# A change to a kernel

A Trainium2 kernel in Tile. Each change is traced through the code before it is run; then its result is given, and at the end why.

## The inputs

From the reference program:

~~~python
D_MODEL = 1024
BATCH = 1
SEQ = 2048
DEPTH = 1
HEAD_DIM = 64
N_MIXERS = 4
GROUP_WIDTH = D_MODEL // N_MIXERS
GROUP_HEADS = GROUP_WIDTH // HEAD_DIM
CHUNK = 128
POOL_WINDOWS = (2, 4, 8, 16)
POOL_GROUPS = len(POOL_WINDOWS)
POOL_GROUP_DIM = GROUP_WIDTH // POOL_GROUPS
WINDOW = 128
SWA_Q_HEADS = GROUP_HEADS
SWA_KV_HEADS = 2
SWA_GROUP = SWA_Q_HEADS // SWA_KV_HEADS
SB_HEADS = GROUP_HEADS
SB_BLOCK = 128
N_BUCKETS = 32
MAX_DISTANCE = 128
D_FF = ((8 * D_MODEL // 3 + 255) // 256) * 256
EPS = 1e-6
IN_SIZES = (GROUP_WIDTH, GROUP_WIDTH, GROUP_WIDTH,
            GROUP_WIDTH, SWA_KV_HEADS * HEAD_DIM, SWA_KV_HEADS * HEAD_DIM,
            GROUP_WIDTH, GROUP_WIDTH, GROUP_WIDTH)
D_IN = sum(IN_SIZES)
kernel_name = "hybrid_parallel_headgroup_trunk"
_first_inputs = setup_inputs
_narrow_inputs = setup_inputs
~~~

The reference program's inputs, by name, type and shape:

~~~text
x: float32 [1, 2048, 1024]
w_in: float32 [1, 1024, 2048]
w_out: float32 [1, 1024, 1024]
sgu_w: float32 [1, 4, 128, 128]
sgu_b: float32 [1, 4, 128]
pool_w: float32 [1, 4, 64, 64]
pool_scale: float32 [1, 256]
swa_sinks: float32 [1, 4]
rel_bias: float32 [32, 4]
mix_out_gain: float32 [1, 1024]
norm_mix: float32 [1, 1024]
norm_ffn: float32 [1, 1024]
w_gate_up: float32 [1, 1024, 5632]
w_down: float32 [1, 2816, 1024]
norm_final: float32 [1024]
~~~

## The kernel

This version passes the check below.

~~~python
import math
from contextlib import ExitStack
import numpy as np
import concourse.bass as bass
import concourse.tile as tile
from concourse import mybir
F32 = mybir.dt.float32
F32R = mybir.dt.float32r
AF = mybir.ActivationFunctionType
ALU = mybir.AluOpType
PSUM = bass.MemoryType.PSUM
P = 128
T = 2048
D = 1024
KT = D // P
DFF = 2816
NF = DFF // P
HD = 64
CH = 512
NCH = T // CH
NB = T // P
SUB = 256
NS = T // SUB
EPS = 1e-6
NEG = -1e30
TCKW = dict(schedule_with_timeline_sim=True)
GELU_C = 2.0 * math.sqrt(2.0 / math.pi)
A_U, A_V, B_IN, C_Q, C_K, C_V, D_Q, D_K, D_V = 0, 256, 512, 768, 1024, 1152, 1280, 1536, 1792
def _t5_bucket(dist):
    df = np.maximum(dist, 1).astype(np.float32)
    large = 16 + (np.log(df / np.float32(16)) / np.float32(math.log(8.0)) * np.float32(16)).astype(np.int32)
    return np.where(dist < 16, dist, np.minimum(large, 31))
def _constants():
    c = {}
    c["ident"] = np.eye(P, dtype=np.float32)
    c["ones"] = np.ones((P, P), np.float32)
    c["stack"] = np.concatenate([np.eye(HD, dtype=np.float32)] * 2, 0)
    j = np.arange(384)
    dist = 255 - j
    inside = (dist >= 0) & (dist < P)
    b = _t5_bucket(np.clip(dist, 0, P - 1))
    oh = np.zeros((32, 384), np.float32)
    oh[b[inside], j[inside]] = 1.0
    c["onehot"] = oh
    c["outside"] = np.where(inside, 0.0, NEG).astype(np.float32)[None, :]
    win = np.array([2, 4, 8, 16])
    inv = np.zeros((P, 2), np.float32)
    head = np.zeros((P, 2, 16), np.float32)
    for g in range(4):
        rows = slice((g % 2) * HD, (g % 2) * HD + HD)
        inv[rows, g // 2] = 1.0 / win[g]
        head[rows, g // 2] = 1.0 / np.minimum(np.arange(16) + 1, win[g])
    c["inv"] = inv
    c["head"] = head
    return c
def _layout(inputs):
    f = {k: np.asarray(v, dtype=np.asarray(v).dtype) for k, v in inputs.items()}
    a = {}
    x = f["x"][0]
    a["x"] = x
    a["xT"] = x.T
    w = f["w_in"][0].reshape(KT, P, 2048).transpose(1, 0, 2)
    def cols(*ranges):
        return np.concatenate([w[:, :, lo:lo + n] for lo, n in ranges], 2)
    cm = [cols((o, P)) for o in (D_K, D_Q, B_IN, B_IN + P, D_K + P, D_Q + P, C_K, C_Q, C_Q + P)]
    a["w_cm"] = np.stack(cm, 0)
    a["w_v"] = cols((D_V, 256), (C_V, P))
    a["w_a"] = cols((A_U, 512))
    a["w_out"] = f["w_out"][0]
    gu = f["w_gate_up"][0].reshape(KT, P, 2, NF, P)
    a["w_gu"] = gu.transpose(3, 1, 2, 0, 4)
    a["w_down"] = f["w_down"][0]
    for n in ("norm_mix", "mix_out_gain"):
        a[n] = f[n][0].reshape(KT, P).T
    a["norm_ffn"] = f["norm_ffn"]
    a["norm_final"] = f["norm_final"][None, :]
    a["sgu_wT"] = f["sgu_w"][0].transpose(2, 0, 1)
    a["sgu_bT"] = f["sgu_b"][0].T
    a["pool_w"] = f["pool_w"][0]
    a["pool_scale"] = f["pool_scale"]
    a["swa_sinks"] = f["swa_sinks"]
    a["rel_bias"] = f["rel_bias"]
    for n, v in _constants().items():
        a["c_" + n] = v
    return {n: np.ascontiguousarray(v) for n, v in a.items()}
TB = 1024
NT = TB // P
KS = NCH + 1
ON_G = [(7, 1), (7, 3)]
MIX = 0.5
LEAD = 3
EARLY = False
def build(nc, tc, A):
    with ExitStack() as top:
        _build(nc, tc, A, top)
def _build(nc, tc, A, top):
    V, S, G = nc.vector, nc.scalar, nc.gpsimd
    def load(out, in_):
        nc.sync.dma_start(out, in_)
    const = top.enter_context(tc.tile_pool(name="const", bufs=1))
    dram = top.enter_context(tc.tile_pool(name="dram", bufs=1, space=bass.MemoryType.DRAM))
    yd = [dram.tile([SUB, D], F32, name=f"yd{s}") for s in range(NS)]
    vd = [dram.tile([CH, 256], F32, name=f"vd{c}") for c in range(NCH)]
    x2d = [dram.tile([CH, D], F32, name=f"x2d{c}") for c in range(NCH)]
    hn = [dram.tile([P, D], F32, name=f"hn{i}") for i in range(NB)]
    biasd = dram.tile([4, P, 384], F32, name="biasd")
    cd = [dram.tile([3, P, SUB], F32, name=f"cd{s}") for s in range(NS)]
    rbcd = [dram.tile([P, SUB], F32, name=f"rbcd{s}") for s in range(NS)]
    gmix = const.tile([P, KT], F32, name="gmix")
    load(gmix, A["norm_mix"])
    mhalf = const.tile([P, 16], F32, name="mhalf")
    G.memset(mhalf, -0.5)
    ident = const.tile([P, P], F32, name="ident")
    ones = const.tile([P, P], F32, name="ones")
    def rstd(out, ss, n, pool):
        k = ss.shape[-1]
        t = pool.tile([P, k], F32, name="rs_t", tag=f"rs{k}", bufs=2)
        V.tensor_scalar(t, ss, 1.0 / n, EPS, op0=ALU.mult, op1=ALU.add)
        G.tensor_tensor(out, t, mhalf[:, :k], op=ALU.pow)
    def normed(pool, x, g, out):
        ss = pool.tile([P, 1], F32, name="fss", tag="fss", bufs=2)
        S.activation(out, x, AF.Square, accum_out=ss)
        r = pool.tile([P, 1], F32, name="fr", tag="fr", bufs=2)
        rstd(r, ss, D, pool)
        V.scalar_tensor_tensor(out, x, r, g, op0=ALU.mult, op1=ALU.mult)
    psum = top.enter_context(tc.tile_pool(name="psum", bufs=2, space=PSUM))
    rx = const.tile([P, NB], F32, name="rx")
    with ExitStack() as ph1:
        c1 = ph1.enter_context(tc.tile_pool(name="c1", bufs=1, side="left"))
        sb = ph1.enter_context(tc.tile_pool(name="sb", bufs=2, side="left"))
        stack = c1.tile([P, HD], F32, name="stack")
        tfix = [c1.tile([P, CH + 1], F32, name=f"tfix{i}") for i in range(2)]
        for t in tfix:
            G.memset(t[:, CH:CH + 1], 1.0)
        tcount = [0]
        kstack = [c1.tile([P, KS, CH], F32R, name=f"kstack{h}") for h in range(2)]
        vstack = c1.tile([P, NB, 2, P], F32R, name="vstack")
        spare = []
        def raw_tile(shape, name):
            if spare and name == "wraw":
                tag, n = spare.pop(0)
                return sb.tile(shape, F32, name=name, tag=tag, bufs=n)
            return pp.tile(shape, F32, name=name, tag="raw", bufs=3)
        def stats(s):
            ss = pp.tile([P, 2], F32, name="ss")
            for i in range(2):
                b = 2 * s + i
                xt = raw_tile([P, D], "xt")
                load(xt, A["x"][b * P:(b + 1) * P, :])
                S.activation(xt, xt, AF.Square, accum_out=ss[:, i:i + 1])
            r = rx[:, 2 * s:2 * s + 2]
            rstd(r, ss, D, pp)
            bc = psum.tile([P, CH], F32, name="bc", tag="ms", bufs=1)
            for i in range(2):
                dg = pp.tile([P, P], F32, name="dg", tag="k1")
                V.tensor_scalar(dg, ident, rx[:, 2 * s + i:2 * s + i + 1], None, op0=ALU.mult)
                nc.tensor.matmul(bc[:, i * P:(i + 1) * P], ones, dg, start=True, stop=True)
            rbc = pp.tile([P, SUB], F32, name="rbc", tag="rbc", bufs=2)
            S.copy(rbc, bc[:, :SUB])
            load(rbcd[s], rbc)
            return rbc
        def stored_stats(s):
            rbc = pp.tile([P, SUB], F32, name="rbc", tag="rbc", bufs=2)
            load(rbc, rbcd[s])
            return rbc
        def make_h(s, on_v=()):
            tok = slice(s * SUB, (s + 1) * SUB)
            out = []
            for q in range(2):
                xr = raw_tile([P, 4, SUB], "xr")
                load(xr, A["xT"][q * CH:(q + 1) * CH, tok].rearrange("(k p) t -> p k t", p=P))
                h = pp.tile([P, 4, 2, SUB], F32R, name="h", tag="h", bufs=4)
                S.copy(h[:, :, 0], xr)
                (V if q in on_v else G).tensor_tensor(h[:, :, 1], xr, h[:, :, 0].bitcast(F32), op=ALU.subtract)
                out.append(h)
            return out
        def split_w(src, name, tag="w", bufs=4, eng=G, k0=0, step=KT):
            _, kt, n = src.shape
            w = (fa if tag == "wv" else pp).tile([P, 2, kt, n], F32R, name=name, tag=tag, bufs=bufs)
            per = min(kt, D // n, step)
            for k in range(0, kt, per):
                raw = raw_tile([P, per, n], "wraw")
                load(raw, src[:, k:k + per])
                g = gmix[:, k0 + k:k0 + k + per].rearrange("p (k o) -> p k o", o=1).broadcast_to([P, per, n])
                V.tensor_tensor(raw, raw, g, op=ALU.mult)
                S.copy(w[:, 0, k:k + per], raw)
                eng.tensor_tensor(w[:, 1, k:k + per], raw, w[:, 0, k:k + per].bitcast(F32), op=ALU.subtract)
            return w
        banks = ["mm", "mm", "z", "z", "tr", "tr"]
        def bank_of():
            return psum.tile([P, CH], F32, name="ps", tag=banks.pop(0) if banks else "mm")
        def proj_cm(h, w):
            ps = bank_of()
            o = ps[:, :SUB]
            for k in range(KT):
                hk = h[k // 4][:, k % 4]
                nc.tensor.matmul(o, w[:, 0, k], hk[:, 0], start=k == 0, stop=False)
                nc.tensor.matmul(o, w[:, 0, k], hk[:, 1], start=False, stop=False)
                nc.tensor.matmul(o, w[:, 1, k], hk[:, 0], start=False, stop=k == KT - 1)
            return o
        def proj_tm(h, w, n, i):
            ps = bank_of()
            o = ps[:, :n]
            t = slice(i * P, (i + 1) * P)
            for k in range(KT):
                hk = h[k // 4][:, k % 4, :, t]
                nc.tensor.matmul(o, hk[:, 0], w(k, 0), start=k == 0, stop=False)
                nc.tensor.matmul(o, hk[:, 0], w(k, 1), start=False, stop=False)
                nc.tensor.matmul(o, hk[:, 1], w(k, 0), start=False, stop=k == KT - 1)
            return o
        def scaled(ps, rbc):
            t = pp.tile([P, SUB], F32, name="sc", tag="k1")
            V.tensor_tensor(t, ps, rbc, op=ALU.mult)
            return t
        def dup_q(t, outs, cols):
            for h in range(2):
                q = outs[h]
                r = slice(h * HD, h * HD + HD)
                o = slice((1 - h) * HD, (1 - h) * HD + HD)
                S.copy(q[r, 0, cols], t[r])
                V.tensor_tensor(q[r, 1, cols], t[r], q[r, 0, cols].bitcast(F32), op=ALU.subtract)
                S.copy(q[o, :, cols], q[r, :, cols].bitcast(F32))
        def stack_k(t, outs):
            for h in range(2):
                r = slice(h * HD, h * HD + HD)
                o = slice((1 - h) * HD, (1 - h) * HD + HD)
                S.copy(outs[h][r], t[r])
                V.tensor_tensor(outs[h][o], t[r], outs[h][r].bitcast(F32), op=ALU.subtract)
        def put_v(b, src, scale=1.0):
            src = src.rearrange("p (h d) -> p h d", h=2)
            S.activation(vstack[:, b, :, 0:HD], src, AF.Copy, scale=scale)
            V.scalar_tensor_tensor(vstack[:, b, :, HD:P], src, scale, vstack[:, b, :, 0:HD].bitcast(F32),
                                   op0=ALU.mult, op1=ALU.subtract)
        def stick(c, pair, q):
            ysb = sb.tile([P, 4, 2, HD], F32, name="ysb", tag="ysb", bufs=1)
            acc = [None, None]
            carry = [[1.0] * 4 for _ in range(2)]
            def weights(h, j, i, out):
                n = P * (i + 1) if j == c else CH
                c0 = CH - n
                z = psum.tile([P, CH], F32, name="z", tag="z")
                qs = slice(i * P, (i + 1) * P)
                ks = kstack[h][:, (pair * NCH + j) % KS, :n]
                nc.tensor.matmul(z[:, :n], q[h][:, 0, qs], ks, start=True, stop=False)
                nc.tensor.matmul(z[:, :n], q[h][:, 1, qs], ks, start=False, stop=True)
                t = tfix[tcount[0] % 2]
                tcount[0] += 1
                S.activation(t[:, c0:CH], z[:, :n], AF.Sigmoid, scale=-0.125)
                spare_q = pair == 1 and c == NCH - 1 and i == 3
                w = sb.tile([P, CH], F32, name="s", tag="dq" if spare_q else "s", bufs=4 if spare_q else 6)
                S.activation(w[:, c0:], z[:, :n], AF.Sigmoid, scale=0.125)
                if j == c:
                    for tl, fill in ((t, 1.0), (w, 0.0)):
                        G.affine_select(out=tl[:, CH - P:CH], in_=tl[:, CH - P:CH], pattern=[[-1, P]],
                                        compare_op=ALU.is_gt, fill=fill, base=0, channel_multiplier=1)
                pr = sb.tile([P, CH + 1], F32, name="pr", tag="pr", bufs=2)
                V.tensor_tensor_scan(pr[:, c0:][:, ::-1], t[:, c0:][:, ::-1], t[:, c0:][:, ::-1],
                                     carry[h][i], op0=ALU.mult, op1=ALU.bypass)
                if j > 0:
                    carry[h][i] = sb.tile([P, 1], F32, name="cr", tag="cr", bufs=12)
                    S.copy(carry[h][i], pr[:, c0:c0 + 1])
                (G if (4 * pair + c, i) in ON_G else V).tensor_tensor(w[:, c0:], w[:, c0:], pr[:, c0 + 1:], op=ALU.mult)
                out.append(w)
            def turn(h, j, kb, wq):
                lo = kb if j == c else 0
                r = slice(lo * P, CH)
                tr = psum.tile([P, CH], F32, name="tr", tag="tr")
                for i in range(lo, 4):
                    col = (3 - i + kb) * P if j == c else kb * P
                    nc.tensor.transpose(tr[:, i * P:(i + 1) * P], wq[i][:, col:col + P], ident)
                wt = sb.tile([P, 2, CH], F32R, name="wt", tag="wt", bufs=2)
                S.copy(wt[:, 0, r], tr[:, r])
                V.tensor_tensor(wt[:, 1, r], tr[:, r], wt[:, 0, r].bitcast(F32), op=ALU.subtract)
                return h, j, kb, r, wt
            def values(h, j, kb, r, wt):
                vs = vstack[:, 4 * j + kb, h, :]
                first = j == c and kb == 0
                if first:
                    acc[h] = psum.tile([P, CH], F32, name="acc", tag="acc", bufs=1)
                nc.tensor.matmul(acc[h][:, r], vs, wt[:, 0, r], start=first, stop=False)
                nc.tensor.matmul(acc[h][:, r], vs, wt[:, 1, r], start=False, stop=j == 0 and kb == 3)
                if j == 0 and kb == 3:
                    finish(h)
            def finish(h):
                accs = sb.tile([P, CH], F32, name="accs", tag="accs", bufs=1)
                S.copy(accs, acc[h])
                yp = psum.tile([P, CH], F32, name="yp", tag="acc", bufs=1)
                for i in range(4):
                    nc.tensor.matmul(yp[:, i * HD:(i + 1) * HD], accs[:, i * P:(i + 1) * P], stack,
                                     start=True, stop=True)
                S.copy(ysb[:, :, h, :], yp[:, :4 * HD].rearrange("p (i d) -> p i d", d=HD))
            groups = [(h, j) for h in range(2) for j in range(c, -1, -1)]
            prev, late = None, None
            for g in groups + [None]:
                wq = []
                for i in range(4):
                    if g:
                        weights(*g, i, wq)
                        yield 0.45
                    if prev:
                        now = turn(*prev[0], i, prev[1])
                        yield 0.45
                        if late:
                            values(*late)
                            yield 0.45
                        late = now
                prev = (g, wq)
            values(*late)
            col = 768 + pair * P
            for i in range(2):
                load(yd[2 * c + i][:, col:col + P].rearrange("(b p) d -> p b d", p=P),
                     ysb[:, 2 * i:2 * i + 2].rearrange("p b h d -> p b (h d)"))
        def store_y(s, lo, hi, tile_):
            load(yd[s][:, lo:hi].rearrange("(b p) d -> p b d", p=P), tile_)
        def make_bias():
            work = raw_tile([P, D], "bwork")
            oh, rb, lh, om = work[:32, :384], work[:32, 896:900], work[:32, 768:896], work[:, 384:768]
            load(rb, A["rel_bias"])
            load(oh, A["c_onehot"])
            load(om, A["c_outside"].broadcast_to([P, 384]))
            for h in range(4):
                V.tensor_copy(lh, rb[:, h:h + 1].broadcast_to([32, P]))
                bp = psum.tile([P, CH], F32, name="bp", tag="ms", bufs=1)
                nc.tensor.matmul(bp[:, :384], lh, oh, start=True, stop=True)
                bs = raw_tile([P, 384], "bs")
                V.tensor_tensor(bs, bp[:, :384], om, op=ALU.add)
                load(biasd[h], bs)
        def mixer_c():
            sinks = fa.tile([P, 4], F32, name="sinks", bufs=1)
            load(sinks, A["swa_sinks"].broadcast_to([P, 4]))
            block = fa.tile([P, 24 * 256], F32, name="block", tag="wv", bufs=1)
            bias = block[:, 0:4 * 256].rearrange("p (h k) -> p h k", h=4)
            lgs = [block[:, (4 + 8 * i) * 256:(12 + 8 * i) * 256].rearrange("p (i h k) -> p i h k", i=2, h=4)
                   for i in range(2)]
            block_et = block[:, 20 * 256:22 * 256].rearrange("p (h k) -> p h k", h=2)
            block_cv = block[:, 22 * 256:22 * 256 + 3 * P].rearrange("p (b d) -> p b d", b=3)
            ck = fa.tile([P, 2, P + SUB], F32R, name="ck", tag="v", bufs=1)
            for h in range(4):
                flat = biasd[h].rearrange("p j -> (p j)")
                load(bias[:, h, :], flat[127:127 + P * 383].rearrange("(p j) -> p j", j=383)[:, :256])
            def bank(name):
                tag, n = {"z": (("mm", 2), ("z", 2)), "trc": (("ms", 1), ("tr", 2)),
                          "o": (("mm", 2), ("acc", 1))}[name][len(att)]
                return psum.tile([P, CH], F32, name=name, tag=tag, bufs=n)
            def both_halves(rows):
                n, w = rows.shape
                return rows.rearrange("(o d) t -> o d t", o=1).broadcast_to([2, n, w])
            last_ck = [ck]
            def keys(s):
                prev = last_ck[0]
                ck = att[0].tile([P, 2, P + SUB], F32R, name="ck", tag="ck") if att else prev
                last_ck[0] = ck
                if s > 0:
                    V.tensor_copy(ck[:, :, 0:P], prev[:, :, SUB:].bitcast(F32))
                kr = (att or [fa])[0].tile([P, 2, SUB], F32, name="kr", tag="ga")
                for g in range(2):
                    load(kr[:, g], both_halves(cd[s][0, g * HD:(g + 1) * HD, :]))
                S.copy(ck[:, :, P:], kr)
                V.tensor_tensor(ck[HD:, :, P:], kr[HD:], ck[HD:, :, P:].bitcast(F32), op=ALU.subtract)
                return ck
            def queries(s, g):
                pool = (att or [fa])[0]
                qr = pool.tile([P, 2, SUB], F32, name="qr", tag="ga")
                for hd in range(2):
                    load(qr[:, hd], both_halves(cd[s][1 + g, hd * HD:(hd + 1) * HD, :]))
                if att:
                    q = pool.tile([P, 2, 2, SUB], F32R, name="cq", tag="gb")
                    S.copy(q[:, :, 0], qr)
                    G.tensor_tensor(q[:, :, 1], qr, q[:, :, 0].bitcast(F32), op=ALU.subtract)
                    return [q[:, hd] for hd in range(2)]
                q = []
                for hd in range(2):
                    q.append(pool.tile([P, 2, SUB], F32R, name="cq", tag="gb"))
                    S.copy(q[hd][:, 0], qr[:, hd])
                    G.tensor_tensor(q[hd][:, 1], qr[:, hd], q[hd][:, 0].bitcast(F32), op=ALU.subtract)
                return q
            def swa(s):
                ck = keys(s)
                lg = lgs[s % 2]
                for g in range(2):
                    q = queries(s, g)
                    for i in range(2):
                        lo = P if s == 0 and i == 0 else 0
                        z = bank("z")
                        zv = z.rearrange("p (h k) -> p h k", h=2)
                        for hd in range(2):
                            for u in range(2):
                                nc.tensor.matmul(zv[:, hd, lo:], q[hd][:, u, i * P:(i + 1) * P],
                                                 ck[:, g, i * P + lo:i * P + 256], start=u == 0, stop=u == 1)
                        V.scalar_tensor_tensor(lg[:, i, 2 * g:2 * g + 2, lo:], zv[:, :, lo:], 0.125,
                                               bias[:, 2 * g:2 * g + 2, lo:], op0=ALU.mult, op1=ALU.add)
                        if lo:
                            V.memset(lg[:, i, 2 * g:2 * g + 2, :lo], NEG)
                        yield 0.5
                yield 0.0
                cv, ets = block_cv, [block_et] * 4
                if att:
                    cv = att[0].tile([P, 3, P], F32, name="cv", tag="cv")
                    ets = [att[0].tile([P, 2, 256], F32, name="et", tag="et") for _ in range(4)]
                if s > 0:
                    load(cv[:, 0, :], vd[(s - 1) // 2][(1 - s % 2) * SUB + P:(1 - s % 2) * SUB + 2 * P, P:])
                load(cv[:, 1:3, :], vd[s // 2][(s % 2) * SUB:(s % 2 + 1) * SUB, P:].rearrange("(b p) d -> p b d", p=P))
                nm = fa.tile([P, 2, 4], F32, name="nm", tag="nm")
                V.tensor_reduce(nm, lg, axis=mybir.AxisListType.X, op=ALU.max)
                sk = sinks.rearrange("p (o h) -> p o h", o=1).broadcast_to([P, 2, 4])
                V.tensor_tensor(nm, nm, sk, op=ALU.max)
                es = fa.tile([P, 2, 4], F32, name="es", tag="es")
                V.tensor_tensor(es, sk, nm, op=ALU.subtract)
                V.tensor_scalar(nm, nm, -1.0, None, op0=ALU.mult)
                S.activation(es, es, AF.Exp)
                su = fa.tile([P, 2, 4], F32, name="su", tag="su")
                for i in range(2):
                    for hd in range(4):
                        S.activation(lg[:, i, hd, :], lg[:, i, hd, :], AF.Exp, bias=nm[:, i, hd:hd + 1],
                                     accum_out=su[:, i, hd:hd + 1])
                V.tensor_tensor(su, su, es, op=ALU.add)
                V.reciprocal(su, su)
                for i in range(2):
                    b = 2 * s + i
                    blocks = [1] if b == 0 else [0, 1]
                    r = slice(blocks[0] * P, 256)
                    o = bank("o")
                    for g in range(2):
                        tr = bank("trc")
                        et = ets[2 * i + g]
                        trv = tr.rearrange("p (h k) -> p h k", h=2)
                        for hd in range(2):
                            for u in blocks:
                                nc.tensor.transpose(trv[:, hd, u * P:(u + 1) * P],
                                                    lg[:, i, 2 * g + hd, u * P:(u + 1) * P], ident)
                        S.copy(et[:, :, r], trv[:, :, r])
                        yield 0.45
                        for hd in range(2):
                            for u in blocks:
                                nc.tensor.matmul(o[:, (2 * g + hd) * HD:(2 * g + hd + 1) * HD],
                                                 et[:, hd, u * P:(u + 1) * P], cv[:, i + u, g * HD:(g + 1) * HD],
                                                 start=u == blocks[0], stop=u == 1)
                        yield 0.45
                    ob = o[:, :256].rearrange("p (h d) -> p h d", h=4)
                    sb_ = su[:, i, :].rearrange("p (h o) -> p h o", o=1).broadcast_to([P, 4, HD])
                    V.tensor_tensor(lg[:, i, 0].rearrange("p (h d) -> p h d", h=4), ob, sb_, op=ALU.mult)
                store_y(s, 512, 768, lg[:, :, 0])
            return swa
        def mixer_a():
            sgw = pp.tile([P, 4, P], F32, name="sgw", tag="cw", bufs=1)
            load(sgw, A["sgu_wT"])
            G.affine_select(out=sgw, in_=sgw, pattern=[[0, 4], [1, P]], compare_op=ALU.is_ge, fill=0.0, base=0,
                            channel_multiplier=-1)
            sgb = pp.tile([P, 4], F32, name="sgb", bufs=1)
            load(sgb, A["sgu_bT"])
            def gelu(ps, r):
                xs = fa.tile([P, 512], F32, name="xs", tag="ga")
                S.activation(xs, ps, AF.Copy, scale=r)
                q = fa.tile([P, 512], F32, name="gq", tag="gb")
                S.activation(q, ps, AF.Square, scale=r)
                V.tensor_scalar(q, q, 0.044715, 1.0, op0=ALU.mult, op1=ALU.add)
                V.tensor_tensor(q, q, xs, op=ALU.mult)
                S.activation(q, q, AF.Sigmoid, scale=GELU_C)
                G.tensor_tensor(q, q, xs, op=ALU.mult)
                return q
            def sgu(s, h, w):
                u = pp.tile([P, 2, 256], F32, name="u", tag="u", bufs=1)
                v = fa.tile([P, 2, 256], F32, name="v", tag="v", bufs=1)
                for i in range(2):
                    ps = proj_tm(h, w, 512, i)
                    yield 5.2
                    g = gelu(ps, rx[:, 2 * s + i:2 * s + i + 1])
                    V.tensor_copy(u[:, i, :], g[:, 0:256])
                    gv = g[:, 256:].rearrange("p (h d) -> p h d", h=4)
                    mu = pp.tile([P, 4], F32, name="mu", tag="mu")
                    V.tensor_reduce(mu, gv, axis=mybir.AxisListType.X, op=ALU.add)
                    V.tensor_scalar(mu, mu, -1.0 / HD, None, op0=ALU.mult)
                    mb = mu.rearrange("p (h o) -> p h o", o=1).broadcast_to([P, 4, HD])
                    V.tensor_tensor(gv, gv, mb, op=ALU.add)
                    sq = pp.tile([P, 256], F32, name="sq", tag="k1")
                    G.tensor_tensor(sq, g[:, 256:], g[:, 256:], op=ALU.mult)
                    vs = pp.tile([P, 4], F32, name="vs", tag="vs")
                    V.tensor_reduce(vs, sq.rearrange("p (h d) -> p h d", h=4), axis=mybir.AxisListType.X, op=ALU.add)
                    rv = pp.tile([P, 4], F32, name="rv", tag="rv")
                    rstd(rv, vs, HD, pp)
                    rb = rv.rearrange("p (h o) -> p h o", o=1).broadcast_to([P, 4, HD])
                    V.tensor_tensor(v[:, i, :].rearrange("p (h d) -> p h d", h=4), gv, rb, op=ALU.mult)
                yield 0.0
                for hd in range(4):
                    r = slice(hd * HD, (hd + 1) * HD)
                    m = psum.tile([P, CH], F32, name="m", tag="ms", bufs=1)
                    mv = m[:, :P].rearrange("p (i d) -> p i d", i=2)
                    nc.tensor.matmul(mv, sgw[:, hd, :], v[:, :, r], start=True, stop=True)
                    V.scalar_tensor_tensor(u[:, :, r], mv, sgb[:, hd:hd + 1], u[:, :, r], op0=ALU.add, op1=ALU.mult)
                store_y(s, 0, 256, u)
            return sgu
        def mixer_b():
            cw = pp.tile([P, 4, P], F32, name="cw", tag="cw", bufs=1)
            poolw, pscale = cw[:, 0:2], cw[:, 2:4]
            V.memset(poolw, 0.0)
            for g in range(4):
                r = slice((g % 2) * HD, (g % 2) * HD + HD)
                load(poolw[r, g // 2, r], A["pool_w"][g])
            load(pscale.rearrange("p t d -> p (t d)"), A["pool_scale"].broadcast_to([P, 256]))
            pinv = pp.tile([P, 2], F32, name="pinv", bufs=1)
            load(pinv, A["c_inv"])
            phead = pp.tile([P, 2, 16], F32, name="phead", bufs=1)
            load(phead, A["c_head"])
            hist = [pp.tile([P, 16], F32, name=f"hist{t}", bufs=1) for t in range(2)]
            for t in range(2):
                V.memset(hist[t], 0.0)
            def pool(s, h, ws, rbc):
                yb = pp.tile([P, 2, 256], F32, name="yb", tag="u", bufs=1)
                W = SUB + 16
                for t in range(2):
                    ps = proj_cm(h, ws[t])
                    yield 2.6
                    xs = fa.tile([P, W], F32, name="pxs", tag="ga")
                    V.tensor_copy(xs[:, 0:16], hist[t])
                    V.tensor_tensor(xs[:, 16:], ps, rbc, op=ALU.mult)
                    if s < NS - 1:
                        V.tensor_copy(hist[t], xs[:, SUB:])
                    cur = xs
                    sums = []
                    for step in ([1, 2] if t == 0 else [1, 2, 4, 8]):
                        nx = fa.tile([P, W], F32, name="pnx", tag="v" if step == 4 else "gb", bufs=1 if step == 4 else 2)
                        lo = 2 * step - 1
                        V.tensor_tensor(nx[:, lo:], cur[:, lo:], cur[:, lo - step:W - step], op=ALU.add)
                        sums.append(nx)
                        cur = nx
                    pl = pp.tile([P, SUB], F32, name="pl", tag="k1")
                    for half, sm in ((0, sums[-2]), (1, sums[-1])):
                        r = slice(half * HD, half * HD + HD)
                        V.scalar_tensor_tensor(pl[r], sm[r, 16:], pinv[r, t:t + 1], xs[r, 16:],
                                               op0=ALU.mult, op1=ALU.subtract)
                        if s == 0:
                            V.tensor_tensor(pl[r, :16], sm[r, 16:32], phead[r, t, :], op=ALU.mult)
                            V.tensor_tensor(pl[r, :16], pl[r, :16], xs[r, 16:32], op=ALU.subtract)
                    o = psum.tile([P, CH], F32, name="po", tag="ms", bufs=1)
                    for i in range(2):
                        nc.tensor.matmul(o[:, i * P:(i + 1) * P], pl[:, i * P:(i + 1) * P], poolw[:, t, :],
                                         start=True, stop=True)
                    sc = pscale[:, t].rearrange("p (o d) -> p o d", o=1).broadcast_to([P, 2, P])
                    V.tensor_tensor(yb[:, :, t * P:(t + 1) * P], o[:, :SUB].rearrange("p (i d) -> p i d", i=2), sc,
                                    op=ALU.mult)
                store_y(s, 256, 512, yb)
            return pool
        def load_wo():
            gout = ring.tile([P, KT], F32, name="gout", bufs=1)
            load(gout, A["mix_out_gain"])
            for k in range(KT):
                raw = ring.tile([P, D], F32, name="oraw", tag="raw", bufs=2)
                load(raw, A["w_out"][k * P:(k + 1) * P, :])
                w = ring.tile([P, 2, D], F32R, name="wo", tag="w")
                S.activation(w[:, 0], raw, AF.Copy, scale=gout[:, k:k + 1])
                V.scalar_tensor_tensor(w[:, 1], raw, gout[:, k:k + 1], w[:, 0].bitcast(F32),
                                       op0=ALU.mult, op1=ALU.subtract)
                wo.append(w)
                yield
        def split_T(src, dst, banks):
            for half in range(2):
                tag, n = banks[half]
                tr = psum.tile([P, CH], F32, name="ytr", tag=tag, bufs=n)
                for k in range(4):
                    kk = half * 4 + k
                    nc.tensor.transpose(tr[:, k * P:(k + 1) * P], src[:, kk * P:(kk + 1) * P], ident)
                trv = tr.rearrange("p (k t) -> p k t", k=4)
                S.copy(dst[half][:, :, 0, :], trv)
                V.tensor_tensor(dst[half][:, :, 1, :], trv, dst[half][:, :, 0, :].bitcast(F32), op=ALU.subtract)
        def fill_h(x, hT, i, b, banks):
            load(x, hn[b])
            split_T(x, halves(hT, i), banks)
        def halves(hT, i):
            return [hT[:, half * 4:half * 4 + 4, :, i * P:(i + 1) * P] for half in range(2)]
        def out_proj(op, wo, gffn):
            def prepare(b):
                y = op.tile([P, D], F32, name="y", tag="y")
                load(y, yd[b // 2][(b % 2) * P:(b % 2 + 1) * P, :])
                xr = op.tile([P, D], F32, name="xres", tag="xres")
                load(xr, A["x"][b * P:(b + 1) * P, :])
                ss = op.tile([P, 4], F32, name="oss", tag="oss")
                for m in range(4):
                    junk = fa.tile([P, 256], F32, name="junk", tag="vt", bufs=1)
                    S.activation(junk, y[:, m * 256:(m + 1) * 256], AF.Square, accum_out=ss[:, m:m + 1])
                r = op.tile([P, 4], F32, name="orr", tag="orr")
                rstd(r, ss, 256, op)
                for m in range(4):
                    V.tensor_scalar(y[:, m * 256:(m + 1) * 256], y[:, m * 256:(m + 1) * 256], r[:, m:m + 1], None,
                                    op0=ALU.mult)
                yT = [op.tile([P, 4, 2, P], F32R, name="yT", tag="yT", bufs=3) for _ in range(2)]
                split_T(y, yT, (("ms", 1), ("ms", 1)))
                return y, xr, yT
            def finish(b, y, xr):
                load(x2d[b // 4][(b % 4) * P:(b % 4 + 1) * P, :], xr)
                if b < TB // P:
                    normed(op, xr, gffn, y)
                    load(hn[b], y)
            yield -NS
            ready = prepare(0)
            for b in range(NB):
                y, xr, yT = ready
                if b + 1 < NB:
                    if (b + 1) % 2 == 0:
                        yield (b + 1) // 2 - NS
                    ready = prepare(b + 1)
                    yield 0.9
                for half in range(2):
                    cs = slice(half * CH, (half + 1) * CH)
                    ps = psum.tile([P, CH], F32, name="ops", tag="mm")
                    for k in range(KT):
                        yk = yT[k // 4][:, k % 4]
                        nc.tensor.matmul(ps, yk[:, 0, :], wo[k][:, 0, cs], start=k == 0, stop=False)
                        nc.tensor.matmul(ps, yk[:, 0, :], wo[k][:, 1, cs], start=False, stop=False)
                        nc.tensor.matmul(ps, yk[:, 1, :], wo[k][:, 0, cs], start=False, stop=k == KT - 1)
                    V.tensor_tensor(xr[:, cs], ps, xr[:, cs], op=ALU.add)
                    yield 5.5
                finish(b, y, xr)
        def new_q():
            return [sb.tile([P, 2, CH], F32R, name="dq", tag="dq", bufs=4) for _ in range(2)]
        def merge(main, fill, ratio):
            due = 0.0
            for cost in main:
                due += cost * ratio
                while due > 0:
                    got = next(fill, None)
                    if got is None:
                        due = -1e9
                    else:
                        due -= got
        def tokens(s):
            return slice(s * SUB, (s + 1) * SUB), slice((s % 2) * SUB, (s % 2 + 1) * SUB)
        fps = ExitStack()
        fas = ExitStack()
        fa = fas.enter_context(tc.tile_pool(name="feeda", bufs=2, side="right", reuse_waits="tile"))
        pp = fps.enter_context(tc.tile_pool(name="feed", bufs=2, side="right", reuse_waits="tile"))
        q, vts = {}, {}
        done, alone, projected = [0], [0], [0]
        att = []
        def attend(swa):
            late = iter(())
            for s in range(NS):
                while projected[0] <= s:
                    yield 0.1
                now = swa(s)
                for cost in now:
                    yield cost
                    if cost == 0.0:
                        break
                yield from late
                done[0] = s
                late = now
            yield from late
            done[0] = NS
        def keys_queries(n, s, h, rbc, w_k, w_q):
            half = slice((s % 2) * SUB, (s % 2 + 1) * SUB)
            stack_k(scaled(proj_cm(h, w_k), rbc), [k[:, n % KS, half] for k in kstack])
            yield 2.6
            dup_q(scaled(proj_cm(h, w_q), rbc), q[n], half)
            yield 2.6
        def feed():
            yield ("chunk", 0)
            spare.extend([("dq", 4)] * 4 + [("wt", 2)] * 2)
            hs = {0: make_h(0, (1,))}
            w_k = split_w(A["w_cm"][0], "w_k", eng=V, step=4)
            w_q = split_w(A["w_cm"][1], "w_q", eng=V)
            load(ident, A["c_ident"])
            load(ones, A["c_ones"])
            rbcs = {0: stats(0)}
            w_v = split_w(A["w_v"], "w_v", "wv", 1)
            w_b = [split_w(A["w_cm"][2 + t], f"w_b{t}", eng=V) for t in range(2)]
            spare.clear()
            load(stack, A["c_stack"])
            q[0] = new_q()
            pool = mixer_b()
            for s in range(NS):
                c = s // 2
                half = slice((s % 2) * SUB, (s % 2 + 1) * SUB)
                if s % 2 == 0 and c > 0:
                    yield ("chunk", c)
                    q[c] = new_q()
                hs[(s + 1) % NS] = make_h((s + 1) % NS)
                yield 0.5
                h = hs.pop(s) if s else hs.pop(0)
                rbc = rbcs.pop(s)
                yield from keys_queries(c, s, h, rbc, w_k, w_q)
                if s + 1 < NS:
                    rbcs[s + 1] = stats(s + 1)
                if s == NS - 1:
                    w_k1 = split_w(A["w_cm"][4], "w_k")
                    w_q1 = split_w(A["w_cm"][5], "w_q")
                vt = fa.tile([P, 2, 256], F32, name="vt", tag="vt", bufs=1)
                for i in range(2):
                    ps = proj_tm(h, lambda k, u: w_v[:, u, k], 384, i)
                    r = rx[:, 2 * s + i:2 * s + i + 1]
                    put_v(2 * s + i, ps[:, 0:P], r)
                    S.activation(vt[:, i, :], ps[:, P:], AF.Copy, scale=r)
                    yield 3.9
                load(vd[c][half, :].rearrange("(b p) d -> p b d", p=P), vt)
                if s == NS - 1:
                    w_a = [split_w(A["w_a"][:, 0:6], "w_a", "wv", 1)]
                yield from pool(s, h, w_b, rbc)
                if s == 3:
                    make_bias()
            w_a.append(split_w(A["w_a"][:, 6:8], "w_a", k0=6))
            w_c = [split_w(A["w_cm"][6], "w_c")]
            sgu = mixer_a()
            def wa(k, u):
                return w_a[k // 6][:, u, k % 6]
            def load_v(c):
                vts[c] = fa.tile([P, 4, P], F32, name="vt", tag="vt", bufs=1)
                load(vts[c], vd[c][:, 0:P].rearrange("(b p) d -> p b d", p=P))
            late = [iter(())]
            def gate(s):
                now = sgu(s, hs[s], wa)
                for cost in now:
                    yield cost
                    if cost == 0.0:
                        break
                yield from late[0]
                late[0] = now
            yield ("chunk", NCH)
            q[NCH] = new_q()
            hs[1] = make_h(1)
            yield 0.5
            load_v(0)
            yield from keys_queries(NCH, 0, hs[0], stored_stats(0), w_k1, w_q1)
            yield from keys_queries(NCH, 1, hs[1], stored_stats(1), w_k1, w_q1)
            for s in range(2):
                yield from gate(s)
                hs.pop(s)
                hs[s + 2] = make_h(s + 2)
                yield 0.5
            for s in (2, 3):
                yield from gate(s)
            for c in range(1, NCH):
                yield ("chunk", NCH + c)
                q[NCH + c] = new_q()
                load_v(c)
                for s in (2 * c, 2 * c + 1):
                    yield from keys_queries(NCH + c, s, hs.pop(s), stored_stats(s), w_k1, w_q1)
                    n = (s + 2) % NS
                    hs[n] = make_h(n)
                    yield 0.5
                if c + 1 < NCH:
                    for s in (2 * c + 2, 2 * c + 3):
                        yield from gate(s)
            yield from late[0]
            yield ("chunk", 2 * NCH)
            w_c += [split_w(A["w_cm"][6 + g], "w_c") for g in (1, 2)]
            sw.append(attend(mixer_c()))
            for s in range(NS):
                h = hs.pop(s)
                rbc = stored_stats(s)
                for g in range(3):
                    if g < 2:
                        st = pp.tile([P, g + 1, SUB], F32, name="st", tag=("k1", "u")[g], bufs=2 - g)
                    V.tensor_tensor(st[:, max(g - 1, 0)], proj_cm(h, w_c[g]), rbc, op=ALU.mult)
                    yield 2.6
                    if g != 1:
                        load(cd[s][g - g // 2:g + 1].rearrange("g p t -> p g t"), st)
                    for _ in range({4: 3, 5: 3, 6: 3}.get(s, 0) if not alone[0] else 0):
                        cost = next(sw[0])
                        if cost:
                            yield cost
                projected[0] = s + 1
                if s + 2 < NS:
                    hs[s + 2] = make_h(s + 2)
                    yield 0.5
        sw = []
        source = feed()
        reached = [0]
        def upto(limit):
            while reached[0] < limit:
                got = next(source, None)
                if got is None:
                    return
                if isinstance(got, tuple):
                    reached[0] = got[1]
                else:
                    yield got
        ratios = (38 / 10.8, 38 / 21.6, 38 / 32.4, 52 / 43.2, 31 / 10.8, 31 / 21.6, 1.0, 1.0)
        for n in range(2 * NCH):
            c, pair = n % NCH, n // NCH
            for _ in upto(n + 1):
                pass
            if pair:
                for i in range(4):
                    put_v(4 * c + i, vts[c][:, i, :])
            merge(stick(c, pair, q[n]), upto(n + 2 if n < 6 else 99), ratios[n])
        ph1.close()
        alone[0] = 1
        ring = top.enter_context(tc.tile_pool(name="ring", bufs=8, side="left", reuse_waits="tile"))
        deep = ExitStack()
        wo = []
        rows = load_wo()
        if EARLY:
            for _ in rows:
                pass
        for _ in upto(99):
            next(rows, None)
            for _ in range(LEAD):
                next(sw[0])
        for _ in rows:
            pass
        fps.close()
        att.append(deep.enter_context(tc.tile_pool(name="attend", bufs=2, side="left", reuse_waits="tile")))
        with tc.tile_pool(name="ph3", bufs=2, side="right", reuse_waits="tile") as p3:
            gf = att[0].tile([P, D], F32, name="gf", bufs=1)
            load(gf, A["norm_ffn"].broadcast_to([P, D]))
            hT = None
            todo = list(range(NT))
            def attended(cost):
                while cost > 0:
                    got = next(sw[0], None)
                    if got is None:
                        return False
                    cost -= got
                return True
            for cost in out_proj(p3, wo, gf):
                if cost < 0.0:
                    need = int(cost) + NS + 1
                    while done[0] < need:
                        next(sw[0], None)
                    continue
                if hT is None and not attended(cost * MIX):
                    deep.close()
                    fh = top.enter_context(tc.tile_pool(name="fh", bufs=1, side="left", reuse_waits="tile"))
                    hT = fh.tile([P, KT, 2, TB], F32R, name="hT", tag="hT")
                    gffn = fh.tile([P, D], F32, name="gffn", tag="g")
                    load(gffn, A["norm_ffn"].broadcast_to([P, D]))
                    hx = fa.tile([P, 6, D], F32, name="hx", tag="wv", bufs=1)
                elif hT is not None and todo and cost > 1:
                    i = todo.pop(0)
                    fill_h(hx[:, i % 6], hT, i, i, (("z", 2), ("z", 2)))
            for i in todo:
                fill_h(hx[:, i % 6], hT, i, i, (("z", 2), ("z", 2)))
        fas.close()
    with ExitStack() as ph4:
        fp = ph4.enter_context(tc.tile_pool(name="fp", bufs=2, side="right", reuse_waits="tile"))
        def fsplit(src):
            raw = ring.tile([P, D], F32, name="fraw", tag="raw", bufs=2)
            load(raw, src)
            w = ring.tile([P, 2, D], F32R, name="fw", tag="w")
            S.copy(w[:, 0], raw)
            G.tensor_tensor(w[:, 1], raw, w[:, 0].bitcast(F32), op=ALU.subtract)
            return w
        def row_rstd(x):
            ss = fp.tile([P, 2], F32, name="fss", tag="fss")
            junk = fp.tile([P, CH], F32, name="junk", tag="sg")
            for half in range(2):
                S.activation(junk, x[:, half * CH:(half + 1) * CH], AF.Square, accum_out=ss[:, half:half + 1])
            V.tensor_tensor(ss[:, 0:1], ss[:, 0:1], ss[:, 1:2], op=ALU.add)
            r = fp.tile([P, 1], F32, name="fr", tag="fr")
            rstd(r, ss[:, 0:1], D, fp)
            return r
        def next_x(i):
            b = NT + i
            rows = x2d[b // 4][(b % 4) * P:(b % 4 + 1) * P, :]
            x = fp.tile([P, D], F32, name="h2", tag="h2")
            load(x, rows)
            r = row_rstd(x)
            V.scalar_tensor_tensor(x, x, r, gffn, op0=ALU.mult, op1=ALU.mult)
            load(hn[b], x)
        for blk in range(T // TB):
            xa = []
            acts = []
            for f in range(NF):
                ws = [fsplit(A["w_gu"][f, :, u].rearrange("p k m -> p (k m)")) for u in range(2)]
                pss = [[psum.tile([P, CH], F32, name="gu", tag=("mm", "z")[u]) for _ in range(2)] for u in range(2)]
                def gate_up(u, ns):
                    for k in range(KT):
                        sl = slice(k * P, (k + 1) * P)
                        for wi, hi in ((0, 0), (0, 1), (1, 0)):
                            for n in ns:
                                nc.tensor.matmul(pss[u][n], ws[u][:, wi, sl], hT[:, k, hi, n * CH:(n + 1) * CH],
                                                 start=k == 0 and wi == 0 and hi == 0, stop=k == KT - 1 and wi == 1)
                if f == 0 or f == NF - 1 and blk == 0:
                    for n in range(2):
                        for u in range(2):
                            gate_up(u, (n,))
                else:
                    for u in range(2):
                        gate_up(u, (0, 1))
                if f == 0:
                    for b in range(blk * NT, (blk + 1) * NT):
                        x = fp.tile([P, D], F32, name="xa", tag="xa", bufs=NT)
                        load(x, x2d[b // 4][(b % 4) * P:(b % 4 + 1) * P, :])
                        xa.append(x)
                if blk == 0 and 0 < f <= NT:
                    next_x(f - 1)
                a = [fp.tile([P, 2, CH], F32R, name="act", tag="act", bufs=5) for _ in range(2)]
                for n in range(2):
                    sg = fp.tile([P, CH], F32, name="sg", tag="sg")
                    S.activation(sg, pss[0][n], AF.Sigmoid)
                    V.tensor_tensor(sg, pss[0][n], sg, op=ALU.mult)
                    V.tensor_tensor(sg, pss[1][n], sg, op=ALU.mult)
                    S.copy(a[n][:, 0], sg)
                    V.tensor_tensor(a[n][:, 1], sg, a[n][:, 0].bitcast(F32), op=ALU.subtract)
                acts.append((a, fsplit(A["w_down"][f * P:(f + 1) * P, :])))
                if len(acts) == 2 or f == NF - 1:
                    for i in range(NT):
                        t = slice((i % 4) * P, (i % 4 + 1) * P)
                        for n in range(2):
                            cs = slice(n * CH, (n + 1) * CH)
                            ps = psum.tile([P, CH], F32, name="dn", tag="tr")
                            m = [(a[i // 4][:, ai, t], w[:, wi, cs]) for a, w in acts
                                 for ai, wi in ((0, 0), (0, 1), (1, 0))]
                            for j, (l, r) in enumerate(m):
                                nc.tensor.matmul(ps, l, r, start=j == 0, stop=j == len(m) - 1)
                            V.tensor_tensor(xa[i][:, cs], ps, xa[i][:, cs], op=ALU.add)
                        if f == NF - 1 and blk == 0:
                            x = fp.tile([P, D], F32, name="h2", tag="h2")
                            fill_h(x, hT, i, NT + i, (("acc", 1), ("ms", 1)))
                    acts = []
            if blk == 0:
                gfin = fh.tile([P, D], F32, name="gfin", tag="g")
                load(gfin, A["norm_final"].broadcast_to([P, D]))
            for i in range(NT):
                r = row_rstd(xa[i])
                V.scalar_tensor_tensor(xa[i], xa[i], r, gfin, op0=ALU.mult, op1=ALU.mult)
                load(A["out"][blk * TB + i * P:blk * TB + (i + 1) * P, :], xa[i])
def kernel(**inputs):
    import concourse.bacc as bacc
    from concourse.bass_utils import run_bass_kernel_spmd
    arrays = _layout(inputs)
    nc = bacc.Bacc("TRN2", target_bir_lowering=False, num_devices=1)
    A = {n: nc.dram_tensor("in_" + n, v.shape, mybir.dt.from_np(v.dtype), kind="ExternalInput").ap()
         for n, v in arrays.items()}
    A["out"] = nc.dram_tensor("out_0", (T, D), F32, kind="ExternalOutput").ap()
    with tile.TileContext(nc, **TCKW) as tc:
        build(nc, tc, A)
    r = run_bass_kernel_spmd(nc, [{"in_" + n: v for n, v in arrays.items()}], core_ids=[0])
    return r.results[0]["out_0"].reshape(1, T, D)
~~~

## The check

Each version is built for the chip and then run in the instruction-level simulator with its race detector on. The run must end, and the outputs must be finite and agree with the reference within bounds. A version can fail by a data race, a semaphore race, a deadlock, NaN or inf, wrong values, a read of memory that it has not written, or a refusal by the build. The simulator fills memory that was never written with NaN and refuses most reads of bytes that still belong to an earlier tile. Tile gives a tile its slot at its first write; tiles of one tag take their slots in the order in which the code first writes them, while other ready work may be reordered; a deadlock over slots is found when the kernel is built. The race detector takes semaphore waits and drains, with what follows from them, as order. Queue order serves between TensorE's matmuls and transposes, except in the row-tile case below; on another engine it does not order a compute instruction's write after an earlier compute instruction's read, whatever the distance. It also counts as data races, when nothing orders them, two engines on one PSUM bank and 32-partition quadrant, reads included; two matmuls from different row tiles of one tiling mode into one bank and quadrant; and two Pool instructions in which different Q7 cores both read or both write the same 16 partitions, the cores being counted from each operand's start partition. A wait on an engine's compute instruction covers its earlier compute instructions. Most reads of SBUF or PSUM bytes last written under another tensor's name are refused, padding included.

## Change 1, to the kernel above

~~~diff
--- before.py
+++ after.py
@@ -87,6 +87,7 @@
 NT = TB // P
 KS = NCH + 1
 ON_G = [(7, 1), (7, 3)]
+AHEAD = 3
 MIX = 0.5
 LEAD = 3
 EARLY = False
@@ -562,8 +563,7 @@
                 trv = tr.rearrange("p (k t) -> p k t", k=4)
                 S.copy(dst[half][:, :, 0, :], trv)
                 V.tensor_tensor(dst[half][:, :, 1, :], trv, dst[half][:, :, 0, :].bitcast(F32), op=ALU.subtract)
-        def fill_h(x, hT, i, b, banks):
-            load(x, hn[b])
+        def fill_h(x, hT, i, banks):
             split_T(x, halves(hT, i), banks)
         def halves(hT, i):
             return [hT[:, half * 4:half * 4 + 4, :, i * P:(i + 1) * P] for half in range(2)]
@@ -590,6 +590,7 @@
                 if b < TB // P:
                     normed(op, xr, gffn, y)
                     load(hn[b], y)
+                    stored[0] = b + 1
             yield -NS
             ready = prepare(0)
             for b in range(NB):
@@ -631,6 +632,7 @@
         q, vts = {}, {}
         done, alone, projected = [0], [0], [0]
         att = []
+        stored = [0]
         def attend(swa):
             late = iter(())
             for s in range(NS):
@@ -803,7 +805,7 @@
             gf = att[0].tile([P, D], F32, name="gf", bufs=1)
             load(gf, A["norm_ffn"].broadcast_to([P, D]))
             hT = None
-            todo = list(range(NT))
+            todo, loaded = list(range(NT)), []
             def attended(cost):
                 while cost > 0:
                     got = next(sw[0], None)
@@ -811,6 +813,12 @@
                         return False
                     cost -= got
                 return True
+            def filled(i):
+                fill_h(hx[:, i % 6], hT, i, (("z", 2), ("z", 2)))
+            def read():
+                while todo and todo[0] < stored[0] and len(loaded) < AHEAD:
+                    loaded.append(todo.pop(0))
+                    load(hx[:, loaded[-1] % 6], hn[loaded[-1]])
             for cost in out_proj(p3, wo, gf):
                 if cost < 0.0:
                     need = int(cost) + NS + 1
@@ -824,11 +832,15 @@
                     gffn = fh.tile([P, D], F32, name="gffn", tag="g")
                     load(gffn, A["norm_ffn"].broadcast_to([P, D]))
                     hx = fa.tile([P, 6, D], F32, name="hx", tag="wv", bufs=1)
-                elif hT is not None and todo and cost > 1:
-                    i = todo.pop(0)
-                    fill_h(hx[:, i % 6], hT, i, i, (("z", 2), ("z", 2)))
-            for i in todo:
-                fill_h(hx[:, i % 6], hT, i, i, (("z", 2), ("z", 2)))
+                    read()
+                elif hT is not None and cost > 1:
+                    if loaded:
+                        filled(loaded.pop(0))
+                    read()
+            while todo or loaded:
+                if loaded:
+                    filled(loaded.pop(0))
+                read()
         fas.close()
     with ExitStack() as ph4:
         fp = ph4.enter_context(tc.tile_pool(name="fp", bufs=2, side="right", reuse_waits="tile"))
@@ -905,7 +917,8 @@
                             V.tensor_tensor(xa[i][:, cs], ps, xa[i][:, cs], op=ALU.add)
                         if f == NF - 1 and blk == 0:
                             x = fp.tile([P, D], F32, name="h2", tag="h2")
-                            fill_h(x, hT, i, NT + i, (("acc", 1), ("ms", 1)))
+                            load(x, hn[NT + i])
+                            fill_h(x, hT, i, (("acc", 1), ("ms", 1)))
                     acts = []
             if blk == 0:
                 gfin = fh.tile([P, D], F32, name="gfin", tag="g")
~~~

### Trace

1. The diff, in order.
 - `AHEAD = 3` is a new module constant.
 - `fill_h` loses its parameter `b` and its `load(x, hn[b])`. It now only runs `split_T`.
 - `finish` sets `stored[0] = b + 1` after `load(hn[b], y)`, inside `if b < TB // P`.
 - `stored = [0]` is created beside `att`.
 - `todo` gains a companion list `loaded`.
 - `filled` and `read` are new. They touch `hx` (pool `fa`, tag "wv", bufs 1), `hn`, `hT` and PSUM tag "z".
 - The `out_proj` loop calls `read()` right after `hx` is made, then `filled` and `read` on each cost above 1. A `while` loop drains the rest.
 - Phase 4 loads `x` from `hn[NT + i]` explicitly before `fill_h`.

2. Python names. `finish` assigns an element of `stored`, so no local is made. `stored` exists before `out_proj(p3, wo, gf)` starts. `filled` and `read` read `hx` and `hT` from the scope of `_build`. Both are bound before the first call, because `read()` comes after the `hx = fa.tile(...)` line and `filled` needs a nonempty `loaded`. Both `fill_h` calls have four arguments matching `(x, hT, i, banks)`. The names resolve.

3. Can a load of `hn[i]` be traced before its store? `read` requires `todo[0] < stored[0]`, and `stored[0]` becomes b+1 only after `load(hn[b], y)` has been traced. With `stored[0] = 5`, indices 0 to 4 qualify and 5 does not. The store and load name the same DRAM tile `hn[i]`, so Tile sees a read after a write. The Trainium skill (DMA page) says two DMAs on one queue are not ordered and only the completion semaphore is. Here that wait comes from the tracked dependency. The new guard makes explicit the order in which store and load must be traced.

4. Indices and slots. The pool closes when `attended` returns False. Suppose that happens with `stored[0] = 4`. `read()` then loads 0, 1, 2 into slices 0, 1, 2 and stops at `len(loaded) < AHEAD`. At the next cost of 5.5, `filled(0)` runs, then `read()` loads 3 into slice 3. A middle trip fills 2 and loads 5 into slice 5. The next fills 3 and loads 6 into slice 6 % 6 = 0, with 4 and 5 still in `loaded`. Fill 0 was traced three trips earlier. Last, 7 goes to slice 1, whose fill 1 was traced before it. The live window is three of six slices, so no slice is overwritten in trace order before its transposes.

5. Does the DMA into slice 0 for i=6 wait for the TensorE reads of i=0? It is a write over the same region of the same tile `hx`, so Tile's access history gives a wait on the transposes. Every `load` covers all 128 partitions and 1024 columns of its slice, and the eight transposes of `split_T` read just those columns. No NaN or old-tile byte reaches them.

6. The first write of `hx` moves earlier: now it can be at the closing moment. Tag "wv" has one buffer, held before by `block`. Are accesses of `block` still to be traced? `attended` returns False only when `next(sw[0], None)` gives None, that is after the final `yield from late` of `attend` has finished, with its last `store_y(s, 512, 768, lg[:, :, 0])`. All accessors of `block` therefore precede, and its release waits for that store. `out_proj` takes only "vt" from `fa`, so no "wv" tile interposes. The earlier first write has no pending predecessor that would need it.

7. Slot cycle through `hT`. `deep.close()` may come while `finish` still reads `gf`, an attend tile, for some b below 8. `fh` tiles may then cover its bytes, so the first `S.copy` into `hT` can wait for the last reader of `gf`, the normalisation in `finish(7)`. Does `finish(7)` depend on a fill? It needs `y`, `xres`, `yT`, `wo` and PSUM tag "mm". The transposes of `split_T` in `prepare` use "ms". Fills use "z", which nothing in `out_proj` uses. Fills can be held, but they hold nothing that `finish` needs.

8. Could a prefetch block the sync queue ahead of a `y` load? The load of i=6 waits for transpose 0, whose successors may wait on `hT`. An instruction enters an engine's order once its predecessors are placed, so the order stays consistent with dependencies. Even the held chain is limited: transposes 0 need `hx`, `ident` and two "z" banks. With two "z" buffers, fill 0 can be transposed before any `hT` write. The load of i=7 needs fill 1's transposes, so it may wait for `hT`, hence for `finish(7)`. It is traced only after i=6, when `stored[0]` is 8, hence after `finish(7)` itself. No cycle forms.

9. The drain loop. Once `out_proj` ends, b=7 has left `stored[0] = 8`, and blocks 8 to 15 do not alter it. With todo = [6, 7] and loaded = [5], the passes fill 5 and load 6 and 7, fill 6, then fill 7, and stop. If `loaded` were empty, `read()` would fill it, since every index is below 8. The loop terminates and each of the eight columns of `hT` is filled once, in order.

10. PSUM and engines. The banks per fill are as before, "z" twice. S and V both read each `tr`, but V's subtraction reads `dst[half][:, :, 0, :]` that S wrote, so it waits for that S copy and they do not overlap. No compute operand changed type or engine.

11. Phase 4: `load(x, hn[NT + i])` then `fill_h(x, hT, i, ...)` traces the same instructions as the old body. For i=0 it reads `hn[8]`, stored by `next_x(0)` at f=1, well before f=21; for i=7, `hn[15]` at f=8. The `h2` tile is first written by that load, as it was.

12. Weighing. No tile is enlarged. The riskiest new access is the prefetch `load(hx[:, loaded[-1] % 6], hn[loaded[-1]])`, closed by `todo[0] < stored[0]` and `len(loaded) < AHEAD` with 3 below 6. The earlier claim of "wv" is closed by the exhausted `sw[0]`. The forecast is a pass, with small residual risk in the changed schedule.

Verdict before the run: it passes the check (chance of passing: 93 in 100).

### Result

The version passed the check.

## Why change 1 passed

A near version produced NaN or inf:

~~~text
NonfiniteError: hn5_81 has 131072 nan elements, 100%
~~~

From that version to this one:

~~~diff
--- before.py
+++ after.py
@@ -88,6 +88,6 @@
 KS = NCH + 1
 ON_G = [(7, 1), (7, 3)]
-WAIT = 1
-MIX = 0.35
+AHEAD = 3
+MIX = 0.5
 LEAD = 3
 EARLY = False
@@ -591,4 +591,5 @@
                     normed(op, xr, gffn, y)
                     load(hn[b], y)
+                    stored[0] = b + 1
             yield -NS
             ready = prepare(0)
@@ -632,4 +633,5 @@
         done, alone, projected = [0], [0], [0]
         att = []
+        stored = [0]
         def attend(swa):
             late = iter(())
@@ -804,5 +806,5 @@
             load(gf, A["norm_ffn"].broadcast_to([P, D]))
             hT = None
-            todo = list(range(NT))
+            todo, loaded = list(range(NT)), []
             def attended(cost):
                 while cost > 0:
@@ -814,6 +816,8 @@
             def filled(i):
                 fill_h(hx[:, i % 6], hT, i, (("z", 2), ("z", 2)))
-                if i + 6 < NT:
-                    load(hx[:, i], hn[i + 6])
+            def read():
+                while todo and todo[0] < stored[0] and len(loaded) < AHEAD:
+                    loaded.append(todo.pop(0))
+                    load(hx[:, loaded[-1] % 6], hn[loaded[-1]])
             for cost in out_proj(p3, wo, gf):
                 if cost < 0.0:
@@ -829,13 +833,13 @@
                     load(gffn, A["norm_ffn"].broadcast_to([P, D]))
                     hx = fa.tile([P, 6, D], F32, name="hx", tag="wv", bufs=1)
-                    for i in range(6):
-                        load(hx[:, i], hn[i])
-                    wait = WAIT
-                elif hT is not None and todo and cost > 1:
-                    wait -= 1
-                    if wait < 0:
-                        filled(todo.pop(0))
-            while todo:
-                filled(todo.pop(0))
+                    read()
+                elif hT is not None and cost > 1:
+                    if loaded:
+                        filled(loaded.pop(0))
+                    read()
+            while todo or loaded:
+                if loaded:
+                    filled(loaded.pop(0))
+                read()
         fas.close()
     with ExitStack() as ph4:
~~~

The prefetch could most easily have broken by tracing a load of `hn[i]` before `finish(i)` traces `load(hn[b], y)`. Tile can only order a read after a write that the code has already traced. An earlier-traced read has no producer and sees unwritten DRAM, which the simulator fills with NaN.

In this version `read` loads only while `todo[0] < stored[0]`, and `stored[0] = b + 1` follows the store. Index 5 therefore cannot be loaded until the count is at least 6.

The near version has no such test. As soon as `hx` exists it runs `for i in range(6):` with `load(hx[:, i], hn[i])`, however many rows `finish` has stored. Its message reports `hn5_81` with 131072 NaN elements, 100%. That is 128 × 1024, the whole tile, so `hn[5]` was read with nothing stored in it. Likely the attention generator ran out before `finish(5)` was traced. `WAIT = 1` delays only the fills, not these loads, so it could not help.

The second risk is slice reuse in `hx`. `len(loaded) < AHEAD` keeps at most three loaded and unfilled indices across six slices. A load into a reused slice is thus traced after the earlier fill's transposes, and Tile orders it behind them.

On a chip. No chip run of this version is shown, and a pass in the simulator leaves that open.

The trace in hindsight. The forecast was right, and step 3 decided it by testing the guard against the store.

Step 4 is false in its trips. From `stored[0] = 4` it says "A middle trip fills 2 and loads 5" and "The next fills 3 and loads 6". Each block gives two costs of 5.5, so the count is at most 6 by those trips. Index 6 needs 7 and cannot load with fill 3. Index 5 loads with fill 2 only if the pool closed on the second half's yield. The slice conclusion stands, because later loads only come after more fills.

The result settles the doubts of steps 6 to 8: the build found no slot cycle.

To carry over. When loads of a DRAM tile are moved ahead in a generator-driven Tile kernel, check that every load is traced after its store by a test on what has been stored, not by pacing constants. Then check the prefetch depth against the number of slices.
